# A change to a kernel

A Trainium2 kernel in Tile. Each change is traced through the code before it is run; then its result is given, and at the end why.

## The reference

~~~python
import jax, jax.numpy as jnp
from jax import lax
import numpy as np
D_MODEL = 1024
BATCH = 1
SEQ = 512
DEPTH = 2
D_MIX = D_MODEL
N_MIXERS = 4
D_GROUP = D_MIX // N_MIXERS
HEAD_DIM = 64
N_HEADS = D_GROUP // HEAD_DIM
CONF_KERNEL = 31
SHORT_KERNEL = 3
POOL_WINDOWS = (2, 4, 8, 16)
POOL_GROUP = D_GROUP // len(POOL_WINDOWS)
CHUNK = 128
D_FF = 2816
N_IN_PIECES = 8
D_IN = N_IN_PIECES * D_GROUP
FFN_RESIDUAL = 0.5
EPS = 1e-6
kernel_name = "hybrid_macaron_parallel_conv_pool_gmlp"
def rmsnorm(x, g):
    xf = x.astype(jnp.float32)
    y = xf * lax.rsqrt(jnp.mean(xf * xf, axis=-1, keepdims=True) + EPS)
    return (y * g.astype(jnp.float32)).astype(x.dtype)
def layernorm(x, g, b):
    xf = x.astype(jnp.float32)
    mu = jnp.mean(xf, axis=-1, keepdims=True)
    xc = xf - mu
    y = xc * lax.rsqrt(jnp.mean(xc * xc, axis=-1, keepdims=True) + EPS)
    return (y * g.astype(jnp.float32) + b.astype(jnp.float32)).astype(x.dtype)
def causal_depthwise_conv(x, w):
    k, c = w.shape
    return lax.conv_general_dilated(
        x, w[:, None, :].astype(x.dtype), window_strides=(1,), padding=[(k - 1, 0)],
        dimension_numbers=("NWC", "WIO", "NWC"), feature_group_count=c)
def swiglu(h, w1, w3, w2):
    return (jax.nn.silu(h @ w1) * (h @ w3)) @ w2
def conformer_conv(val, gate, conv_w, conv_b, ln_g, ln_b):
    y = val * jax.nn.sigmoid(gate)
    y = causal_depthwise_conv(y, conv_w) + conv_b
    return jax.nn.silu(layernorm(y, ln_g, ln_b))
def short_gated_conv(b_gate, c_gate, xv, conv_w):
    return b_gate * causal_depthwise_conv(c_gate * xv, conv_w)
def multiscale_pool(xp, pool_w, pool_scale):
    bsz, s, _ = xp.shape
    xf = xp.astype(jnp.float32)
    cs = jnp.cumsum(xf, axis=1)
    pos = jnp.arange(1, s + 1, dtype=jnp.float32)[:, None]
    outs = []
    for g, w in enumerate(POOL_WINDOWS):
        sl = slice(g * POOL_GROUP, (g + 1) * POOL_GROUP)
        c = cs[..., sl]
        lagged = jnp.pad(c, ((0, 0), (w, 0), (0, 0)))[:, :s]
        mean = (c - lagged) / jnp.minimum(pos, float(w))
        outs.append(mean - xf[..., sl])
    d = jnp.stack(outs, axis=2).astype(xp.dtype)
    y = jnp.einsum("bsgc,gcd->bsgd", d, pool_w).reshape(bsz, s, D_GROUP)
    return y * pool_scale
def chunked_spatial_gating(u, v, ln_g, ln_b, w_s, b_s):
    bsz, s, _ = v.shape
    v = layernorm(v, ln_g, ln_b)
    vc = v.reshape(bsz, s // CHUNK, CHUNK, N_HEADS, HEAD_DIM)
    mask = jnp.tril(jnp.ones((CHUNK, CHUNK), dtype=bool))
    ws = jnp.where(mask[None], w_s, 0.0).astype(v.dtype)
    mixed = jnp.einsum("hts,bnshc->bnthc", ws, vc) + b_s.T[None, None, :, :, None]
    return u * mixed.reshape(bsz, s, D_GROUP)
def setup_inputs(seed: int = 0) -> dict:
    key = jax.random.key(seed)
    ks = iter(jax.random.split(key, 32))
    def nrm(shape, scale):
        return jax.random.normal(next(ks), shape, dtype=jnp.float32) * scale
    def gain(shape):
        return 1.0 + nrm(shape, 0.02)
    L = DEPTH
    return {
        "x": nrm((BATCH, SEQ, D_MODEL), 1.0),
        "ffn1_norm": gain((L, D_MODEL)),
        "ffn1_w1": nrm((L, D_MODEL, D_FF), D_MODEL ** -0.5),
        "ffn1_w3": nrm((L, D_MODEL, D_FF), D_MODEL ** -0.5),
        "ffn1_w2": nrm((L, D_FF, D_MODEL), D_FF ** -0.5),
        "mix_norm": gain((L, D_MODEL)),
        "w_in": nrm((L, D_MODEL, D_IN), D_MODEL ** -0.5),
        "conf_conv_w": nrm((L, CONF_KERNEL, D_GROUP), CONF_KERNEL ** -0.5),
        "conf_conv_b": nrm((L, D_GROUP), 0.02),
        "conf_ln_g": gain((L, D_GROUP)),
        "conf_ln_b": nrm((L, D_GROUP), 0.02),
        "sconv_w": nrm((L, SHORT_KERNEL, D_GROUP), SHORT_KERNEL ** -0.5),
        "pool_w": nrm((L, len(POOL_WINDOWS), POOL_GROUP, POOL_GROUP), POOL_GROUP ** -0.5),
        "pool_scale": 1.0 + nrm((L, D_GROUP), 0.1),
        "gmlp_ln_g": gain((L, D_GROUP)),
        "gmlp_ln_b": nrm((L, D_GROUP), 0.02),
        "gmlp_w_s": nrm((L, N_HEADS, CHUNK, CHUNK), CHUNK ** -0.5),
        "gmlp_b_s": 1.0 + nrm((L, N_HEADS, CHUNK), 0.02),
        "w_out": nrm((L, D_MIX, D_MODEL), D_MIX ** -0.5),
        "ffn2_norm": gain((L, D_MODEL)),
        "ffn2_w1": nrm((L, D_MODEL, D_FF), D_MODEL ** -0.5),
        "ffn2_w3": nrm((L, D_MODEL, D_FF), D_MODEL ** -0.5),
        "ffn2_w2": nrm((L, D_FF, D_MODEL), D_FF ** -0.5),
        "final_norm": gain((D_MODEL,)),
    }
def reference(x, ffn1_norm, ffn1_w1, ffn1_w3, ffn1_w2, mix_norm, w_in,
              conf_conv_w, conf_conv_b, conf_ln_g, conf_ln_b, sconv_w,
              pool_w, pool_scale, gmlp_ln_g, gmlp_ln_b, gmlp_w_s, gmlp_b_s,
              w_out, ffn2_norm, ffn2_w1, ffn2_w3, ffn2_w2, final_norm):
    for l in range(DEPTH):
        h = rmsnorm(x, ffn1_norm[l])
        x = x + FFN_RESIDUAL * swiglu(h, ffn1_w1[l], ffn1_w3[l], ffn1_w2[l])
        h = rmsnorm(x, mix_norm[l])
        p = h @ w_in[l]
        a_val, a_gate, s_b, s_c, s_x, pool_in, g_u, g_v = jnp.split(p, N_IN_PIECES, axis=-1)
        y_a = conformer_conv(a_val, a_gate, conf_conv_w[l], conf_conv_b[l],
                             conf_ln_g[l], conf_ln_b[l])
        y_b = short_gated_conv(s_b, s_c, s_x, sconv_w[l])
        y_c = multiscale_pool(pool_in, pool_w[l], pool_scale[l])
        y_d = chunked_spatial_gating(g_u, g_v, gmlp_ln_g[l], gmlp_ln_b[l],
                                     gmlp_w_s[l], gmlp_b_s[l])
        mix = jnp.concatenate([y_a, y_b, y_c, y_d], axis=-1)
        x = x + mix @ w_out[l]
        h = rmsnorm(x, ffn2_norm[l])
        x = x + FFN_RESIDUAL * swiglu(h, ffn2_w1[l], ffn2_w3[l], ffn2_w2[l])
    return rmsnorm(x, final_norm)
_first_inputs = setup_inputs
def setup_inputs(seed=0):
    import zlib
    import numpy as np
    out = dict(_first_inputs(seed))
    spreads = {}
    factors = {'ffn1_norm': 4.308,
     'conf_conv_b': 4.563,
     'conf_ln_g': 7.921,
     'conf_ln_b': 8.0,
     'gmlp_ln_g': 8.0,
     'gmlp_ln_b': 8.0,
     'gmlp_b_s': 5.773,
     'ffn2_norm': 6.94,
     'final_norm': 2.905}
    for name, (base, spread) in spreads.items():
        noise = np.random.default_rng([zlib.crc32(name.encode()), seed]).standard_normal(out[name].shape)
        drawn = base * np.exp(spread * noise) if base else spread * noise
        out[name] = __import__('jax').numpy.asarray(drawn.astype(out[name].dtype))
    for name, factor in factors.items():
        out[name] = (out[name] * factor).astype(out[name].dtype)
    return out
_narrow_inputs = setup_inputs
def setup_inputs(seed=0):
    out = dict(_narrow_inputs(seed))
    wider = {'conf_ln_g': 5.04,
     'conf_ln_b': 4.92,
     'pool_scale': 6.75,
     'gmlp_ln_g': 5.46,
     'gmlp_ln_b': 5.35,
     'gmlp_b_s': 5.21,
     'final_norm': 3.28}
    for name, times in wider.items():
        mean = out[name].mean()
        out[name] = (mean + times * (out[name] - mean)).astype(out[name].dtype)
    return out
_drawn_inputs = setup_inputs
def setup_inputs(seed=0):
    import zlib
    import numpy as np
    out = dict(_drawn_inputs(seed))
    spreads = {}
    factors = {}
    for name, (base, spread) in spreads.items():
        noise = np.random.default_rng([zlib.crc32(name.encode()), seed]).standard_normal(out[name].shape)
        drawn = base * np.exp(spread * noise) if base else spread * noise
        out[name] = __import__('jax').numpy.asarray(drawn.astype(out[name].dtype))
    for name, factor in factors.items():
        out[name] = (out[name] * factor).astype(out[name].dtype)
    return out
~~~

## The kernel

This version passes the check below.

~~~python
from contextlib import ExitStack
import numpy as np
import concourse.bass as bass
import concourse.tile as tile
from concourse import mybir
from concourse._compat import with_exitstack
from concourse.masks import make_identity
F32 = mybir.dt.float32
F32R = mybir.dt.float32r
I32 = mybir.dt.int32
AF = mybir.ActivationFunctionType
ALU = mybir.AluOpType
P = 128
T = 512
D = 1024
KD = D // P
DFF = 2816
KF = DFF // P
DEPTH = 2
EPS = 1e-6
TAPS = 31
NB = T // P
C_N1, C_NM, C_N2 = 0, 8, 16
C_CW = 24
C_CB = C_CW + 2 * TAPS
C_CG = C_CB + 2
C_CBB = C_CG + 2
C_SW = C_CBB + 2
C_PS = C_SW + 6
C_LAYER = C_PS + 2
C_FN = DEPTH * C_LAYER
C_IW = C_FN + 8
C_R16 = C_IW + 2
C_ALL = C_R16 + 32
@with_exitstack
def trunk(ctx: ExitStack, tc: tile.TileContext, x, par, tab, w13, w2, wi, wg, wo, woa, out):
    nc = tc.nc
    V, S, G, PE = nc.vector, nc.scalar, nc.gpsimd, nc.tensor
    const = ctx.enter_context(tc.tile_pool(name="const", bufs=1))
    acts = ctx.enter_context(tc.tile_pool(name="acts", bufs=1))
    wts = ctx.enter_context(tc.tile_pool(name="wts", bufs=4))
    tmp = ctx.enter_context(tc.tile_pool(name="tmp", bufs=3))
    small = ctx.enter_context(tc.tile_pool(name="small", bufs=2))
    psm = ctx.enter_context(tc.tile_pool(name="psm", bufs=6, space=bass.MemoryType.PSUM))
    psx = ctx.enter_context(tc.tile_pool(name="psx", bufs=2, space=bass.MemoryType.PSUM))
    ones = const.tile([P, 4], F32, name="ones")
    V.memset(ones, 1.0)
    warm = const.tile([P, 4], F32, name="warm")
    S.activation(warm, ones, AF.Sigmoid)
    pt = const.tile([P, C_ALL], F32, name="pt")
    G.dma_start(pt, par)
    xt = [acts.tile([P, T], F32, name=f"x{k}", tag=f"x{k}") for k in range(KD)]
    first = [acts.tile([P, 2, 256], F32, name=f"wf{i}", tag=f"s{16 + i}h") for i in range(4)]
    for k in range(KD):
        nc.sync.dma_start(xt[k], x[k])
        if k % 2 == 0:
            c = slice(k * P, (k + 2) * P)
            nc.sync.dma_start(first[k // 2], w13[0, 0, :, :, c].rearrange("a p c -> p a c"))
    ident = const.tile([P, P], F32, name="ident")
    make_identity(nc, ident)
    mean_w = const.tile([P, P], F32, name="mean_w")
    V.memset(mean_w, 1.0 / 256.0)
    expo = const.tile([P, NB], F32, name="expo")
    V.memset(expo, -0.5)
    def load_w(src, ncol, name):
        raw = wts.tile([P, ncol], F32, tag="raw", name=f"raw_{name}")
        nc.sync.dma_start(raw, src)
        hi = wts.tile([P, ncol], F32R, tag="whi", name=f"whi_{name}")
        S.copy(hi, raw)
        lo = wts.tile([P, ncol], F32R, tag="wlo", name=f"wlo_{name}")
        V.tensor_tensor(lo, raw, hi.bitcast(F32), ALU.subtract)
        return hi, lo
    def mm3(ps, hi, lo, xh, xl, first, last):
        PE.matmul(ps, hi, xh, start=first, stop=False)
        PE.matmul(ps, hi, xl, start=False, stop=False)
        PE.matmul(ps, lo, xh, start=False, stop=last)
    def split(t, name, tag):
        hi = acts.tile([P, T], F32R, tag=f"{tag}h", name=f"{name}h")
        S.copy(hi, t)
        lo = acts.tile([P, T], F32R, tag=f"{tag}l", name=f"{name}l")
        V.tensor_tensor(lo, t, hi.bitcast(F32), ALU.subtract)
        return hi, lo
    def rsqrt(v, n, name):
        y = small.tile([P, n], F32, tag=f"ry{n}", name=f"ry_{name}")
        G.tensor_tensor(y, v, expo[:, 0:n], ALU.pow)
        return y
    def rstd_of(sqs, n, name, b0=0, nb=NB):
        ps = psx.tile([P, 512], F32, tag="aux", name=f"pst_{name}")
        for b in range(nb):
            for i, sq in enumerate(sqs):
                PE.matmul(
                    ps[:, b : b + 1], sq[:, (b0 + b) * P : (b0 + b + 1) * P], ones[:, 0:1],
                    start=(i == 0), stop=(i == len(sqs) - 1),
                )
        v = small.tile([P, nb], F32, tag=f"rv{nb}", name=f"rv_{name}")
        V.tensor_scalar(v, ps[:, 0:nb], 1.0 / n, EPS, ALU.mult, ALU.add)
        return rsqrt(v, nb, name)
    def spread(y, name, nb=NB):
        pr = psx.tile([P, T], F32, tag="aux", name=f"pr_{name}")
        for b in range(nb):
            PE.transpose(pr[:, b * P : (b + 1) * P], y[:, b : b + 1].broadcast_to([P, P]), ident)
        return pr
    def row(pr, name):
        r = small.tile([P, T], F32, tag="R", name=f"R_{name}", bufs=1)
        S.copy(r, pr)
        return r
    class Norm:
        def __init__(self, name, gcol):
            self.name, self.gcol, self.acc, self.h, self.l = name, gcol, None, [], []
        def gained(self, k):
            nm = f"{self.name}_{k}"
            g = pt[:, self.gcol + k : self.gcol + k + 1]
            hi = acts.tile([P, T], F32R, tag=f"gh{k}", name=f"gh_{nm}")
            S.activation(hi, xt[k], AF.Copy, scale=g)
            lo = acts.tile([P, T], F32R, tag=f"gl{k}", name=f"gl_{nm}")
            V.scalar_tensor_tensor(lo, xt[k], g, hi.bitcast(F32), ALU.mult, ALU.subtract)
            self.h.append(hi)
            self.l.append(lo)
        def square(self, k, c=slice(0, T)):
            sq = tmp.tile([P, T], F32, tag="sq", name=f"sq_{self.name}_{k}_{c.start}", bufs=2)
            S.activation(sq[:, c], xt[k][:, c], AF.Square)
            if self.acc is not None:
                V.tensor_tensor(sq[:, c], self.acc[:, c], sq[:, c], ALU.add)
            return sq
        def add(self, k):
            if self.gcol is not None:
                self.gained(k)
            self.acc = self.square(k)
        def stats(self):
            self.rc = rstd_of([self.acc], D, self.name)
        def finish(self):
            self.R = row(spread(self.rc, self.name), self.name)
    def ffn(f, nrm, nxt, name, start=False, end=False):
        ah, al = [], []
        held = []
        j0 = 1 if start else 0
        def up(j, p1, p3):
            h1 = tmp.tile([P, T], F32, tag="h1", name=f"h1_{name}{j}")
            V.tensor_tensor(h1, p1, nrm.R, ALU.mult)
            a = tmp.tile([P, T], F32, tag="a", name=f"a_{name}{j}")
            S.activation(a, h1, AF.Sigmoid)
            V.tensor_tensor(a, a, h1, ALU.mult)
            V.tensor_tensor(a, p3, a, ALU.mult)
            h, l = split(a, f"a_{name}{j}", f"s{j}")
            ah.append(h)
            al.append(l)
        for j in range(KF):
            p1 = psm.tile([P, T], F32, tag="mm", name=f"p1_{name}{j}")
            p3 = psm.tile([P, T], F32, tag="mm", name=f"p3_{name}{j}")
            if start and j == 0:
                ws = []
                for k in range(KD):
                    nrm.gained(k)
                    if k % 2 == 0:
                        i = k // 2
                        hi = acts.tile([P, 2, 256], F32R, name=f"wfh{i}", tag=f"s{16 + i}l")
                        S.copy(hi, first[i])
                        q, hl = divmod(i, 2)
                        lo = acts.tile([P, 2, 256], F32R, name=f"wfl{i}", tag=f"s{20 + q}{'hl'[hl]}")
                        V.tensor_tensor(lo, first[i], hi.bitcast(F32), ALU.subtract)
                    c = slice((k % 2) * P, (k % 2 + 1) * P)
                    for i, p in enumerate((p1, p3)):
                        mm3(p, hi[:, i, c], lo[:, i, c], nrm.h[k], nrm.l[k], k == 0, k == KD - 1)
                for k in range(KD):
                    nrm.acc = nrm.square(k)
            else:
                w1 = load_w(w13[f, j, 0], D, f"{name}a{j}")
                w3 = load_w(w13[f, j, 1], D, f"{name}b{j}")
                for w, p in ((w1, p1), (w3, p3)):
                    for k in range(KD):
                        c = slice(k * P, (k + 1) * P)
                        mm3(p, w[0][:, c], w[1][:, c], nrm.h[k], nrm.l[k], k == 0, k == KD - 1)
                    if j == j0 and p is p1:
                        nrm.stats()
            held.append((j, p1, p3))
            if j == j0:
                nrm.finish()
                half = small.tile([P, T], F32, tag="Rh", name=f"Rh_{name}", bufs=1)
                S.activation(half, nrm.R, AF.Copy, scale=0.5)
            if j >= j0:
                for h in held:
                    up(*h)
                held = []
        def down(m, p, c=slice(0, T)):
            d = tmp.tile([P, T], F32, tag="h1", name=f"d_{name}{m}_{c.start}")
            V.tensor_tensor(d[:, c], p, half[:, c], ALU.mult)
            V.tensor_tensor(xt[m][:, c], xt[m][:, c], d[:, c], ALU.add)
        for m in range(KD):
            parts = ((0, 8), (8, 16), (16, KF))
            ws = [load_w(w2[f, m, :, a * P : b * P], (b - a) * P, f"{name}c{m}_{a}") for a, b in parts]
            def weights(k):
                i = k // 8
                c = slice((k - 8 * i) * P, (k - 8 * i + 1) * P)
                return ws[i][0][:, c], ws[i][1][:, c]
            if end and m == KD - 1:
                tail = [Last(nxt, q) for q in range(2)]
                for q in range(2):
                    c = tail[q].c
                    p = psm.tile([P, 256], F32, tag="mm", name=f"p2_{name}{m}{q}")
                    for k in range(KF):
                        mm3(p, *weights(k), ah[k][:, c], al[k][:, c], k == 0, k == KF - 1)
                        if q == 1 and k == 7:
                            tail[0].stats()
                        if q == 1 and k == 14:
                            tail[0].finish()
                    down(m, p, c)
                tail[1].stats()
                tail[1].finish()
                break
            p = psm.tile([P, T], F32, tag="mm", name=f"p2_{name}{m}")
            for k in range(KF):
                mm3(p, *weights(k), ah[k], al[k], k == 0, k == KF - 1)
            down(m, p)
            nxt.add(m)
    class Last:
        def __init__(self, nrm, q):
            self.nrm, self.q, self.c = nrm, q, slice(q * 256, q * 256 + 256)
        def stats(self):
            sq = self.nrm.square(KD - 1, self.c)
            self.y = rstd_of([sq], D, f"{self.nrm.name}{self.q}", 2 * self.q, 2)
        def finish(self):
            q, c = self.q, self.c
            pr = spread(self.y, f"{self.nrm.name}{q}", 2)
            for i in range(KD // 2):
                o = acts.tile([P, 2, 256], F32, tag=f"g{'hl'[q]}{i}", name=f"o{q}{i}")
                for e in range(2):
                    k = 2 * i + e
                    V.scalar_tensor_tensor(
                        o[:, e], xt[k][:, c], pt[:, C_FN + k : C_FN + k + 1], pr[:, 0:256],
                        ALU.mult, ALU.mult,
                    )
                nc.sync.dma_start(out[2 * i : 2 * i + 2, :, c].rearrange("k p t -> p k t"), o)
    slot = [0]
    def scratch(name, dt=F32, shape=(P, T)):
        i = slot[0]
        slot[0] += 1
        j, hl = divmod(i, 2)
        return acts.tile(list(shape), dt, tag=f"s{j}{'hl'[hl]}", name=name)
    def mixers(l, nrm, nxt):
        base = l * C_LAYER
        nm = f"L{l}"
        slot[0] = 0
        def col(c):
            return pt[:, c : c + 1]
        tg, tw, tp = (scratch(f"tab{i}_{nm}") for i in range(3))
        ws = scratch(f"ws_{nm}", shape=(P, 4, P))
        def tables():
            for i, t in enumerate((tg, tw, tp)):
                nc.sync.dma_start(t, tab[l, i])
            G.affine_select(
                ws, tw.rearrange("p (h t) -> p h t", t=P),
                pattern=[[0, 4], [1, P]], compare_op=ALU.is_ge, fill=0.0, base=0, channel_multiplier=-1,
            )
        def proj(mt):
            w = load_w(wi[l, mt], D, f"{nm}i{mt}")
            p = psm.tile([P, T], F32, tag="mm", name=f"pi_{nm}{mt}")
            for k in range(KD):
                c = slice(k * P, (k + 1) * P)
                mm3(p, w[0][:, c], w[1][:, c], nrm.h[k], nrm.l[k], k == 0, k == KD - 1)
            return p
        ya = []
        for j in range(2):
            pg = proj(2 + j)
            if j == 0:
                nrm.stats()
            pv = proj(j)
            if j == 0:
                nrm.finish()
                R2 = small.tile([P, T], F32, tag="Rh", name=f"R2_{nm}", bufs=1)
                S.activation(R2, nrm.R, AF.Square)
            g = scratch(f"cg_{nm}{j}")
            V.tensor_tensor(g, pg, nrm.R, ALU.mult)
            S.activation(g, g, AF.Sigmoid)
            v = scratch(f"cv_{nm}{j}")
            V.tensor_tensor(v, pv, nrm.R, ALU.mult)
            V.tensor_tensor(v, v, g, ALU.mult)
            ya.append((v, g))
        tables()
        wgt = load_w(wg[l, :, 0:D], D, f"{nm}g0"), load_w(wg[l, :, D : 2 * D], D, f"{nm}g1")
        vn = []
        for bp in range(2):
            pv = psm.tile([P, 2, 256], F32, tag="mm", name=f"pgv_{nm}{bp}")
            for bb in range(2):
                b = 2 * bp + bb
                bs = slice(b * P, (b + 1) * P)
                for k in range(KD):
                    w = wgt[k // 4]
                    c = slice((k % 4) * 256, (k % 4 + 1) * 256)
                    o = pv[:, bb, :]
                    PE.matmul(o, nrm.h[k][:, bs], w[0][:, c], start=(k == 0), stop=False)
                    PE.matmul(o, nrm.h[k][:, bs], w[1][:, c], start=False, stop=False)
                    PE.matmul(o, nrm.l[k][:, bs], w[0][:, c], start=False, stop=(k == KD - 1))
            vt = scratch(f"gv_{nm}{bp}", shape=(P, 2, 256))
            st = small.tile([P, 2, 6], F32, tag="bst", name=f"bst_{nm}{bp}")
            mv = small.tile([P, 2, 2], F32, tag="bmv", name=f"bmv_{nm}{bp}")
            var = small.tile([P, 2], F32, tag="bva", name=f"bva_{nm}{bp}")
            for bb in range(2):
                b = 2 * bp + bb
                S.activation(vt[:, bb], pv[:, bb], AF.Copy, scale=nrm.rc[:, b : b + 1])
                V.bn_stats(st[:, bb], vt[:, bb])
                V.bn_aggr(mv[:, bb], st[:, bb])
            V.tensor_scalar_add(var, mv[:, :, 1], EPS)
            rs = rsqrt(var, 2, f"gl_{nm}{bp}")
            V.scalar_tensor_tensor(var, mv[:, :, 0], -1.0, rs, ALU.mult, ALU.mult)
            for bb in range(2):
                S.activation(
                    vt[:, bb], vt[:, bb], AF.Identity, bias=var[:, bb : bb + 1], scale=rs[:, bb : bb + 1]
                )
            V.tensor_tensor(vt, vt, tg[:, None, 0:256].broadcast_to([P, 2, 256]), ALU.mult)
            V.tensor_tensor(vt, vt, tg[:, None, 256:512].broadcast_to([P, 2, 256]), ALU.add)
            vn.append(vt)
        mix = {}
        def pool(j):
            pp = proj(10 + j)
            xp = scratch(f"px_{nm}{j}")
            V.tensor_tensor(xp, pp, nrm.R, ALU.mult)
            bufs = [scratch(f"pw_{nm}{j}{i}") for i in range(2)]
            cur = xp
            for i, w in enumerate((1, 2) if j == 0 else (1, 2, 4, 8)):
                nx = bufs[i % 2]
                if i < (1 if j == 0 else 3):
                    S.copy(nx[:, 0:w], cur[:, 0:w])
                    V.tensor_tensor(nx[:, w:], cur[:, w:], cur[:, : T - w], ALU.add)
                else:
                    S.copy(nx[0:64], cur[0:64])
                    S.copy(nx[64:P, 0:w], cur[64:P, 0:w])
                    V.tensor_tensor(nx[64:P, w:], cur[64:P, w:], cur[64:P, : T - w], ALU.add)
                cur = nx
            d = bufs[0]
            n = slice(0, 16)
            V.tensor_tensor(d[:, n], cur[:, n], pt[:, C_R16 + 16 * j : C_R16 + 16 * j + 16], ALU.mult)
            V.tensor_tensor(d[:, n], d[:, n], xp[:, n], ALU.subtract)
            V.scalar_tensor_tensor(d[:, 16:], cur[:, 16:], col(C_IW + j), xp[:, 16:], ALU.mult, ALU.subtract)
            return d
        def pooled(j, d):
            py = psx.tile([P, T], F32, tag="aux", name=f"py_{nm}{j}")
            PE.matmul(py, tp[:, 256 + j * P : 256 + (j + 1) * P], d, start=True, stop=True)
            hi = scratch(f"yc_{nm}{j}h", F32R)
            S.activation(hi, py, AF.Copy, scale=col(base + C_PS + j))
            lo = scratch(f"yc_{nm}{j}l", F32R)
            V.scalar_tensor_tensor(lo, py, col(base + C_PS + j), hi.bitcast(F32), ALU.mult, ALU.subtract)
            mix[4 + j] = hi, lo
        def split2(t, name):
            hi = scratch(f"{name}h", F32R)
            S.copy(hi, t)
            lo = scratch(f"{name}l", F32R)
            V.tensor_tensor(lo, t, hi.bitcast(F32), ALU.subtract)
            return hi, lo
        def sconv(j, between):
            pc = proj(6 + j)
            c = scratch(f"sc_{nm}{j}")
            S.copy(c, pc)
            px = proj(8 + j)
            between()
            V.tensor_tensor(c, px, c, ALU.mult)
            V.tensor_tensor(c, c, R2, ALU.mult)
            acc = scratch(f"sa_{nm}{j}")
            for kk in range(3):
                cw = col(base + C_SW + j * 3 + 2 - kk)
                if kk == 0:
                    S.activation(acc, c, AF.Copy, scale=cw)
                else:
                    V.scalar_tensor_tensor(
                        acc[:, kk:], c[:, : T - kk], cw, acc[:, kk:], ALU.mult, ALU.add
                    )
            pb = proj(4 + j)
            V.tensor_tensor(acc, pb, acc, ALU.mult)
            V.tensor_tensor(acc, acc, nrm.R, ALU.mult)
            mix[2 + j] = split2(acc, f"yb_{nm}{j}")
        def gating(j):
            pu = proj(12 + j)
            u = scratch(f"gu_{nm}{j}")
            V.tensor_tensor(u, pu, nrm.R, ALU.mult)
            pm = psx.tile([P, T], F32, tag="aux", name=f"pm_{nm}{j}")
            for b in range(NB):
                for hh in range(2):
                    h = 2 * j + hh
                    PE.matmul(
                        pm[hh * 64 : (hh + 1) * 64, b * P : (b + 1) * P],
                        vn[b // 2][:, b % 2, h * 64 : (h + 1) * 64],
                        ws[:, h, :],
                        start=True, stop=True,
                    )
            y = scratch(f"yd_{nm}{j}")
            V.tensor_tensor(
                y.rearrange("p (n t) -> p n t", t=P), pm.rearrange("p (n t) -> p n t", t=P),
                tp[:, None, j * P : (j + 1) * P].broadcast_to([P, NB, P]), ALU.add,
            )
            V.tensor_tensor(y, y, u, ALU.mult)
            mix[6 + j] = split2(y, f"yd_{nm}{j}")
        ds = [pool(j) for j in range(2)]
        for j in range(2):
            sconv(j, lambda: pooled(j, ds[j]))
        for j in range(2):
            gating(j)
        pw = {}
        def part(m, ks, w, off, first, last):
            for i, k in enumerate(ks):
                c = slice((off + i) * P, (off + i + 1) * P)
                mm3(pw[m], w[0][:, c], w[1][:, c], *mix[k], first and i == 0, last and i == len(ks) - 1)
        def ready(m):
            pw[m] = psm.tile([P, T], F32, tag="mm", name=f"po_{nm}{m}")
            w = wr.pop(m, None) or load_w(wo[l, m], 768, f"{nm}o{m}")
            part(m, (4, 5, 2, 3, 6, 7), w, 0, True, False)
        wr = {}
        for m in range(3):
            ready(m)
        wr[3] = load_w(wo[l, 3], 768, f"{nm}o3")
        for kk in range(TAPS):
            for j in range(2):
                v, acc = ya[j]
                cw = col(base + C_CW + j * TAPS + TAPS - 1 - kk)
                if kk == 0:
                    S.activation(acc, v, AF.Identity, bias=col(base + C_CB + j), scale=cw)
                else:
                    V.scalar_tensor_tensor(acc[:, kk:], v[:, : T - kk], cw, acc[:, kk:], ALU.mult, ALU.add)
        pmn = psx.tile([P, T], F32, tag="aux", name=f"pmn_{nm}")
        for j in range(2):
            PE.matmul(pmn, mean_w, ya[j][1], start=(j == 0), stop=(j == 1))
        ready(3)
        sqs = []
        for j in range(2):
            V.tensor_tensor(ya[j][1], ya[j][1], pmn, ALU.subtract)
            S.activation(ya[j][0], ya[j][1], AF.Square)
            sqs.append(ya[j][0])
        rc = rstd_of(sqs, 256, f"cl_{nm}")
        ready(4)
        pr = spread(rc, f"cl_{nm}")
        ready(5)
        for j in range(2):
            y, sg = ya[j][1], ya[j][0]
            g, b = col(base + C_CG + j), col(base + C_CBB + j)
            V.tensor_tensor(y, y, pr, ALU.mult)
            S.activation(sg, y, AF.Sigmoid, bias=b, scale=g)
            V.tensor_scalar(y, y, g, b, ALU.mult, ALU.add)
            V.tensor_tensor(y, y, sg, ALU.mult)
            mix[j] = split2(y, f"ya_{nm}{j}")
        wa = [load_w(woa[l, i], D, f"{nm}oa{i}") for i in range(2)]
        def done(m):
            part(m, (0, 1), wa[m // 4], 2 * (m % 4), False, True)
            V.tensor_tensor(xt[m], pw[m], xt[m], ALU.add)
            nxt.add(m)
        for m in (0, 1, 2):
            done(m)
        ready(6)
        done(3)
        done(4)
        ready(7)
        for m in (5, 6, 7):
            done(m)
    ctx.enter_context(tc.manual_schedule(engines={mybir.EngineType.PE}))
    nrm = Norm("n0", C_N1)
    for l in range(DEPTH):
        base = l * C_LAYER
        nx = Norm(f"m{l}", base + C_NM)
        ffn(2 * l, nrm, nx, f"f{l}a", start=l == 0)
        nrm, nx = nx, Norm(f"b{l}", base + C_N2)
        mixers(l, nrm, nx)
        nrm = nx
        nx = Norm(f"a{l + 1}", base + C_LAYER + C_N1 if l + 1 < DEPTH else None)
        ffn(2 * l + 1, nrm, nx, f"f{l}b", end=l + 1 == DEPTH)
        nrm = nx
def _lay_out(a):
    f = {k: np.asarray(v) for k, v in a.items()}
    L = DEPTH
    def cols(v):
        return v.reshape(-1, P).T
    par = np.zeros((P, C_ALL), np.float32)
    tab = np.zeros((L, 3, P, T), np.float32)
    for l in range(L):
        b = l * C_LAYER
        par[:, b + C_N1 : b + C_N1 + 8] = cols(f["ffn1_norm"][l])
        par[:, b + C_NM : b + C_NM + 8] = cols(f["mix_norm"][l])
        par[:, b + C_N2 : b + C_N2 + 8] = cols(f["ffn2_norm"][l])
        par[:, b + C_CW : b + C_CW + 2 * TAPS] = (
            f["conf_conv_w"][l].reshape(TAPS, 2, P).transpose(2, 1, 0).reshape(P, -1)
        )
        par[:, b + C_CB : b + C_CB + 2] = cols(f["conf_conv_b"][l])
        par[:, b + C_CG : b + C_CG + 2] = cols(f["conf_ln_g"][l])
        par[:, b + C_CBB : b + C_CBB + 2] = cols(f["conf_ln_b"][l])
        par[:, b + C_SW : b + C_SW + 6] = (
            f["sconv_w"][l].reshape(3, 2, P).transpose(2, 1, 0).reshape(P, -1)
        )
        par[:, b + C_PS : b + C_PS + 2] = cols(f["pool_scale"][l])
        tab[l, 0, :, 0:256] = f["gmlp_ln_g"][l][None]
        tab[l, 0, :, 256:512] = f["gmlp_ln_b"][l][None]
        tab[l, 2, :, 0:256] = (
            np.repeat(f["gmlp_b_s"][l], 64, axis=0).reshape(2, P, P).transpose(1, 0, 2).reshape(P, -1)
        )
        tab[l, 1] = f["gmlp_w_s"][l].transpose(2, 0, 1).reshape(P, -1)
        pw = tab[l, 2, :, 256:512].reshape(P, 2, P)
        for g in range(4):
            r = slice((g % 2) * 64, (g % 2) * 64 + 64)
            pw[r, g // 2, r] = f["pool_w"][l, g]
    par[:, C_FN : C_FN + 8] = cols(f["final_norm"])
    for j, (wa, wb) in enumerate(((2, 4), (8, 16))):
        for r, w in ((slice(0, 64), wa), (slice(64, P), wb)):
            par[r, C_IW + j] = 1.0 / w
            par[r, C_R16 + 16 * j : C_R16 + 16 * j + 16] = 1.0 / np.minimum(np.arange(1, 17), w)
    def up(w):
        return w.reshape(KD, P, KF, P).transpose(2, 1, 0, 3).reshape(KF, P, D)
    def tiles(w, m):
        k = w.shape[0] // P
        return w.reshape(k, P, m, P).transpose(2, 1, 0, 3).reshape(m, P, k * P)
    w13, w2 = [], []
    for l in range(L):
        for n in ("ffn1", "ffn2"):
            w13.append(np.stack([up(f[f"{n}_w1"][l]), up(f[f"{n}_w3"][l])], axis=1))
            w2.append(tiles(f[f"{n}_w2"][l], KD))
    wi = np.stack([tiles(f["w_in"][l][:, : 14 * P], 14) for l in range(L)])
    wg = np.stack(
        [f["w_in"][l][:, 14 * P :].reshape(KD, P, 256).transpose(1, 0, 2).reshape(P, -1) for l in range(L)]
    )
    wt = np.stack([tiles(f["w_out"][l], KD) for l in range(L)]).reshape(L, KD, P, KD, P)
    wo = wt[:, :, :, [4, 5, 2, 3, 6, 7]].reshape(L, KD, P, 768)
    woa = wt[:, :, :, 0:2].reshape(L, 2, 4, P, 256).transpose(0, 1, 3, 2, 4).reshape(L, 2, P, D)
    xT = f["x"].reshape(T, KD, P).transpose(1, 2, 0)
    c = np.ascontiguousarray
    return {
        "x": c(xT), "par": par, "tab": tab, "w13": c(np.stack(w13)), "w2": c(np.stack(w2)),
        "wi": c(wi), "wg": c(wg), "wo": c(wo), "woa": c(woa),
    }
def kernel(**inputs):
    import concourse.bacc as bacc
    from concourse.bass_utils import run_bass_kernel_spmd
    arrays = _lay_out(inputs)
    nc = bacc.Bacc("TRN2", target_bir_lowering=False, num_devices=1)
    args = [
        nc.dram_tensor(n, a.shape, mybir.dt.from_np(a.dtype), kind="ExternalInput").ap()
        for n, a in arrays.items()
    ]
    args.append(nc.dram_tensor("out", (KD, P, T), F32, kind="ExternalOutput").ap())
    with tile.TileContext(nc) as tc:
        trunk(tc, *args)
    r = run_bass_kernel_spmd(nc, [arrays], core_ids=[0])
    got = r.results[0]["out"]
    return np.ascontiguousarray(got.transpose(2, 0, 1).reshape(1, T, D))
~~~

## The check

Each version is built for the chip and then run in the instruction-level simulator with its race detector on. The run must end, and the outputs must be finite and agree with the reference within bounds. A version can fail by a data race, a semaphore race, a deadlock, NaN or inf, wrong values, a read of memory that it has not written, or a refusal by the build. The simulator fills memory that was never written with NaN and refuses most reads of bytes that still belong to an earlier tile. Tile gives a tile its slot at its first write; tiles of one tag take their slots in the order in which the code first writes them, while other ready work may be reordered; a deadlock over slots is found when the kernel is built.

## Change 1, to the kernel above

~~~diff
--- before.py
+++ after.py
@@ -20,6 +20,8 @@
 EPS = 1e-6
 TAPS = 31
 NB = T // P
+WARM = 12
+OUT_ORDER = (0, 1, 6, 2, 3, 7, 4, 5)
 C_N1, C_NM, C_N2 = 0, 8, 16
 C_CW = 24
 C_CB = C_CW + 2 * TAPS
@@ -43,12 +45,14 @@
     small = ctx.enter_context(tc.tile_pool(name="small", bufs=2))
     psm = ctx.enter_context(tc.tile_pool(name="psm", bufs=6, space=bass.MemoryType.PSUM))
     psx = ctx.enter_context(tc.tile_pool(name="psx", bufs=2, space=bass.MemoryType.PSUM))
+    mean_w = const.tile([P, P], F32, name="mean_w")
+    V.memset(mean_w, 1.0 / 256.0)
     ones = const.tile([P, 4], F32, name="ones")
     V.memset(ones, 1.0)
     warm = const.tile([P, 4], F32, name="warm")
     S.activation(warm, ones, AF.Sigmoid)
-    pt = const.tile([P, C_ALL], F32, name="pt")
-    G.dma_start(pt, par)
+    gain = const.tile([P, KD], F32, name="gain")
+    nc.sync.dma_start(gain, par[:, C_N1 : C_N1 + KD])
     xt = [acts.tile([P, T], F32, name=f"x{k}", tag=f"x{k}") for k in range(KD)]
     first = [acts.tile([P, 2, 256], F32, name=f"wf{i}", tag=f"s{16 + i}h") for i in range(4)]
     for k in range(KD):
@@ -56,10 +60,10 @@
         if k % 2 == 0:
             c = slice(k * P, (k + 2) * P)
             nc.sync.dma_start(first[k // 2], w13[0, 0, :, :, c].rearrange("a p c -> p a c"))
+    pt = const.tile([P, C_ALL], F32, name="pt")
+    nc.sync.dma_start(pt, par)
     ident = const.tile([P, P], F32, name="ident")
     make_identity(nc, ident)
-    mean_w = const.tile([P, P], F32, name="mean_w")
-    V.memset(mean_w, 1.0 / 256.0)
     expo = const.tile([P, NB], F32, name="expo")
     V.memset(expo, -0.5)
     def load_w(src, ncol, name):
@@ -109,23 +113,24 @@
             self.name, self.gcol, self.acc, self.h, self.l = name, gcol, None, [], []
         def gained(self, k):
             nm = f"{self.name}_{k}"
-            g = pt[:, self.gcol + k : self.gcol + k + 1]
+            g = (gain if self.gcol == C_N1 else pt)[:, self.gcol + k : self.gcol + k + 1]
             hi = acts.tile([P, T], F32R, tag=f"gh{k}", name=f"gh_{nm}")
             S.activation(hi, xt[k], AF.Copy, scale=g)
             lo = acts.tile([P, T], F32R, tag=f"gl{k}", name=f"gl_{nm}")
             V.scalar_tensor_tensor(lo, xt[k], g, hi.bitcast(F32), ALU.mult, ALU.subtract)
             self.h.append(hi)
             self.l.append(lo)
-        def square(self, k, c=slice(0, T)):
-            sq = tmp.tile([P, T], F32, tag="sq", name=f"sq_{self.name}_{k}_{c.start}", bufs=2)
-            S.activation(sq[:, c], xt[k][:, c], AF.Square)
+        def square(self, k):
+            sq = tmp.tile([P, T], F32, tag="sq", name=f"sq_{self.name}_{k}", bufs=2)
+            S.activation(sq, xt[k], AF.Square)
             if self.acc is not None:
-                V.tensor_tensor(sq[:, c], self.acc[:, c], sq[:, c], ALU.add)
-            return sq
+                V.tensor_tensor(sq, self.acc, sq, ALU.add)
+            self.acc = sq
         def add(self, k):
             if self.gcol is not None:
-                self.gained(k)
-            self.acc = self.square(k)
+                with tc.high_priority(offset=300):
+                    self.gained(k)
+            self.square(k)
         def stats(self):
             self.rc = rstd_of([self.acc], D, self.name)
         def finish(self):
@@ -133,7 +138,7 @@
     def ffn(f, nrm, nxt, name, start=False, end=False):
         ah, al = [], []
         held = []
-        j0 = 1 if start else 0
+        j0 = 1
         def up(j, p1, p3):
             h1 = tmp.tile([P, T], F32, tag="h1", name=f"h1_{name}{j}")
             V.tensor_tensor(h1, p1, nrm.R, ALU.mult)
@@ -148,7 +153,9 @@
             p1 = psm.tile([P, T], F32, tag="mm", name=f"p1_{name}{j}")
             p3 = psm.tile([P, T], F32, tag="mm", name=f"p3_{name}{j}")
             if start and j == 0:
-                ws = []
+                pd = psx.tile([P, T], F32, tag="aux", name="pd")
+                for i in range(WARM):
+                    PE.matmul(pd[:, 0:P], mean_w, mean_w, start=True, stop=True)
                 for k in range(KD):
                     nrm.gained(k)
                     if k % 2 == 0:
@@ -162,7 +169,7 @@
                     for i, p in enumerate((p1, p3)):
                         mm3(p, hi[:, i, c], lo[:, i, c], nrm.h[k], nrm.l[k], k == 0, k == KD - 1)
                 for k in range(KD):
-                    nrm.acc = nrm.square(k)
+                    nrm.square(k)
             else:
                 w1 = load_w(w13[f, j, 0], D, f"{name}a{j}")
                 w3 = load_w(w13[f, j, 1], D, f"{name}b{j}")
@@ -216,8 +223,9 @@
         def __init__(self, nrm, q):
             self.nrm, self.q, self.c = nrm, q, slice(q * 256, q * 256 + 256)
         def stats(self):
-            sq = self.nrm.square(KD - 1, self.c)
-            self.y = rstd_of([sq], D, f"{self.nrm.name}{self.q}", 2 * self.q, 2)
+            sq = tmp.tile([P, T], F32, tag="sq", name=f"sq_{self.nrm.name}{self.q}", bufs=2)
+            S.activation(sq[:, self.c], xt[KD - 1][:, self.c], AF.Square)
+            self.y = rstd_of([self.nrm.acc, sq], D, f"{self.nrm.name}{self.q}", 2 * self.q, 2)
         def finish(self):
             q, c = self.q, self.c
             pr = spread(self.y, f"{self.nrm.name}{q}", 2)
@@ -393,19 +401,18 @@
             sconv(j, lambda: pooled(j, ds[j]))
         for j in range(2):
             gating(j)
-        pw = {}
-        def part(m, ks, w, off, first, last):
-            for i, k in enumerate(ks):
-                c = slice((off + i) * P, (off + i + 1) * P)
-                mm3(pw[m], w[0][:, c], w[1][:, c], *mix[k], first and i == 0, last and i == len(ks) - 1)
-        def ready(m):
-            pw[m] = psm.tile([P, T], F32, tag="mm", name=f"po_{nm}{m}")
-            w = wr.pop(m, None) or load_w(wo[l, m], 768, f"{nm}o{m}")
-            part(m, (4, 5, 2, 3, 6, 7), w, 0, True, False)
-        wr = {}
-        for m in range(3):
-            ready(m)
-        wr[3] = load_w(wo[l, 3], 768, f"{nm}o3")
+        pw, wr = {}, {}
+        def fetch(m):
+            wr[m] = load_w(wo[l, m], 768, f"{nm}o{m}")
+        def part(m, i):
+            if m not in pw:
+                pw[m] = psm.tile([P, T], F32, tag="mm", name=f"po_{nm}{m}")
+            for e in range(2):
+                k = 2 * i + e
+                c = slice(k * P, (k + 1) * P)
+                mm3(pw[m], wr[m][0][:, c], wr[m][1][:, c], *mix[(4, 5, 2, 3, 6, 7)[k]], k == 0, False)
+        for m in range(4):
+            fetch(m)
         for kk in range(TAPS):
             for j in range(2):
                 v, acc = ya[j]
@@ -414,19 +421,26 @@
                     S.activation(acc, v, AF.Identity, bias=col(base + C_CB + j), scale=cw)
                 else:
                     V.scalar_tensor_tensor(acc[:, kk:], v[:, : T - kk], cw, acc[:, kk:], ALU.mult, ALU.add)
+        for m, i in ((0, 0), (0, 1), (1, 0), (1, 1), (0, 2), (1, 2), (2, 0)):
+            part(m, i)
         pmn = psx.tile([P, T], F32, tag="aux", name=f"pmn_{nm}")
         for j in range(2):
             PE.matmul(pmn, mean_w, ya[j][1], start=(j == 0), stop=(j == 1))
-        ready(3)
+        for m, i in ((2, 1), (2, 2), (3, 0)):
+            part(m, i)
         sqs = []
         for j in range(2):
             V.tensor_tensor(ya[j][1], ya[j][1], pmn, ALU.subtract)
             S.activation(ya[j][0], ya[j][1], AF.Square)
             sqs.append(ya[j][0])
         rc = rstd_of(sqs, 256, f"cl_{nm}")
-        ready(4)
+        fetch(4)
+        for m, i in ((3, 1), (3, 2)):
+            part(m, i)
         pr = spread(rc, f"cl_{nm}")
-        ready(5)
+        fetch(5)
+        for m, i in ((4, 0), (4, 1), (4, 2), (5, 0), (5, 1), (5, 2)):
+            part(m, i)
         for j in range(2):
             y, sg = ya[j][1], ya[j][0]
             g, b = col(base + C_CG + j), col(base + C_CBB + j)
@@ -436,18 +450,18 @@
             V.tensor_tensor(y, y, sg, ALU.mult)
             mix[j] = split2(y, f"ya_{nm}{j}")
         wa = [load_w(woa[l, i], D, f"{nm}oa{i}") for i in range(2)]
-        def done(m):
-            part(m, (0, 1), wa[m // 4], 2 * (m % 4), False, True)
-            V.tensor_tensor(xt[m], pw[m], xt[m], ALU.add)
+        for m in OUT_ORDER:
+            if m > 5:
+                fetch(m)
+                for i in range(3):
+                    part(m, i)
+            for k in range(2):
+                c = slice((2 * (m % 4) + k) * P, (2 * (m % 4) + k + 1) * P)
+                w = wa[m // 4]
+                mm3(pw[m], w[0][:, c], w[1][:, c], *mix[k], False, k == 1)
+            with tc.high_priority(offset=300):
+                V.tensor_tensor(xt[m], pw[m], xt[m], ALU.add)
             nxt.add(m)
-        for m in (0, 1, 2):
-            done(m)
-        ready(6)
-        done(3)
-        done(4)
-        ready(7)
-        for m in (5, 6, 7):
-            done(m)
     ctx.enter_context(tc.manual_schedule(engines={mybir.EngineType.PE}))
     nrm = Norm("n0", C_N1)
     for l in range(DEPTH):
~~~

### Trace

**Step 1. Inventory, in the diff's order.**
- Constants: `WARM = 12`, `OUT_ORDER = (0, 1, 6, 2, 3, 7, 4, 5)`.
- Const pool: `mean_w` moves first. A new `gain` [128, 8] is loaded by sync DMA. `pt` is loaded after the `xt` and `first` DMAs, on sync instead of gpsimd.
- `gained`: the scale comes from `gain` when `gcol == C_N1`, else from `pt`.
- `square`: full width only, and it stores `self.acc` itself.
- `add`: `gained` runs under `high_priority`.
- `ffn`: `j0 = 1` always. `pd` (tag `aux`) takes 12 warm matmuls.
- `Last.stats`: own `sq` tile (tag `sq`), and `rstd_of` on two tiles.
- Mixer output: `fetch`, `part(m, i)`, new interleaving over `psm` and `wts`, final loop over `OUT_ORDER`.

**Step 2. `gain` and `pt`.** Is every byte read written first? `nc.sync.dma_start(gain, par[:, C_N1 : C_N1 + KD])` fills 8 columns. `Norm("n0", C_N1)` has gcol 0 and reads columns 0..7. The other norms have gcol 8, 16, `C_LAYER`, `C_LAYER + 8` and `C_LAYER + 16`, none of them 0, so they read `pt`. The last has gcol `None` and skips `gained`. `pt` is written before any of its reads in program order, and Tile draws the dependency. Growth is 32 bytes per partition.

**Step 3. Warm matmuls.** `PE.matmul(pd[:, 0:P], mean_w, mean_w, start=True, stop=True)` uses SBUF fp32 operands and a PSUM output of 512 bytes, inside one bank. `V.memset(mean_w, ...)` precedes it. Nothing reads `pd`, so its `aux` slot is free after the twelfth matmul. Nothing is added to useful sums.

**Step 4. `j0 = 1` everywhere.** Do the banks suffice? At j = 0, `p1` and `p3` take two `mm` slots and stay in `held`. At j = 1 two more are taken, four of six. `nrm.stats()` follows `p1` of j = 1, `nrm.finish()` sets `nrm.R`, and `up` runs for j = 0 and 1. Trip j = 2 takes the remaining two, and j = 3 waits on banks whose `up` reads do not depend on later PE work. Weights: two `load_w` per trip fill the four slots at j = 1, and trip 2 waits on matmuls already issued. `up` appends `ah` in order 0, 1, 2, ..., 21. No cycle.

**Step 5. `Last.stats` and tag `sq`, two slots.** `nrm.acc` (k = 6) stays live to the q = 1 statistics. The q = 0 tile takes the other slot, released after its `rstd_of` matmuls. The q = 1 tile then needs a slot. Slots come from a free pool, so it takes q = 0's, and those matmuls come earlier in PE order. Reads cover columns 0..255 for q = 0 and 256..511 for q = 1, exactly those each `S.activation(sq[:, self.c], ...)` wrote. Each PSUM column finishes its two-matmul group before the next starts, so the bank-wide bit clear of a `start` harms no open group. The sum `acc + sq` equals the earlier one.

**Step 6. Mixer weights and banks.** `fetch(0..3)` fills four `wts` slots. `fetch(4)` needs `wr[0]`, last read by `part(0, 2)`, earlier on PE. `fetch(5)` needs `wr[1]`, last read by `part(1, 2)`. `wa[0]` and `wa[1]` need `wr[2]` and `wr[3]`, both finished by `part(3, 2)`. `fetch(6)` takes `wr[4]`'s slot, `fetch(7)` takes `wr[5]`'s. PSUM: `pw[0..5]` hold all six banks. `pw[6]` is first written on the third trip, after m = 0 and m = 1 are evacuated. `pw[7]` then uses the other. No cycle.

**Step 7. Accumulation content.** `part(m, i)` covers k = 2i, 2i + 1, with `mix[(4, 5, 2, 3, 6, 7)[k]]` against column block k, matching the host's `wt[:, :, :, [4, 5, 2, 3, 6, 7]]`. `start` is set only at k = 0, which is always each m's first part. Other m's use other banks. The tail uses `wa[m // 4]` at block `2 * (m % 4) + k`: for m = 6, `wa[1]` blocks 4 and 5; for m = 5, blocks 2 and 3. That matches `woa`. So `xt[m]` is right after the residual add.

**Step 8. `OUT_ORDER` and `nxt.add`.** Does anything depend on the order in which `add` is called? The sum of squares does not. `gained(k)` does: it ends with `self.h.append(hi)` and `self.l.append(lo)`, onto lists started as `[], []`. The position is therefore the call number, not k. By hand:
- call 0, m = 0: `h[0]` = chunk 0
- call 1, m = 1: `h[1]` = chunk 1
- call 2, m = 6: `h[2]` = chunk 6
- call 3, m = 2: `h[3]` = chunk 2
- call 4, m = 3: `h[4]` = chunk 3
- call 5, m = 7: `h[5]` = chunk 7
- call 6, m = 4: `h[6]` = chunk 4
- call 7, m = 5: `h[7]` = chunk 5

The gain column and the tag `gh{k}` follow the true k, so each tile is right in itself; only its list position is off.

**Step 9. The consumer.** This Norm is `b{l}`, passed to `ffn(2 * l + 1, nrm, nx, ...)`. There `mm3(p, w[0][:, c], w[1][:, c], nrm.h[k], nrm.l[k], ...)` takes `c = slice(k * P, (k + 1) * P)`. The host's `up(w)` lays D rows k*128..k*128+127 of `w1` into block k. So block 2 multiplies chunk 6, block 3 chunk 2, and so on: six of eight contraction blocks meet the wrong activations. Could a line reorder the lists? `__init__` and `gained` keep their list form, and `ffn` indexes by plain k. Nothing in the host layout changes. The other norms are filled by `for m in range(KD)` or `for k in range(KD)`, in order, so both second FFNs are the ones hit.

**Step 10. Size of the effect.** `h @ w1` and `h @ w3` become essentially unrelated sums of similar size, since the weights are random draws. With `ffn2_norm` scaled by 6.94, the second FFN branch is a large part of `x`, in both layers. The output stays finite, because every tile is initialised and sigmoid is bounded.

**Step 11. `high_priority`.** It changes urgency only. Rewriting `gh{k}` still needs the old readers done, and those PE reads (projections, or the FFN up phase) come earlier in PE order. The reordered V add still carries its dependency on `pw[m]`.

**Step 12. Weighing.** Space, slots, banks and operand rules close in steps 2 to 7 and 11. The certain fault on every schedule is the permuted `h` and `l` lists of steps 8 and 9. Nothing found stops the build or the run earlier, so the forecast is a completed run with finite but wrong outputs.

Verdict before the run: it gives wrong values (chance of passing: 3 in 100).

### Result

The version gave wrong values.

~~~text
output 0 (1, 512, 1024): relative error 1.293e+00 (under 2e-2 is asked for); farthest at (0, 398, 369): -12.04791259765625 for 5.584404945373535
~~~

## Trying a fix

Steps 8 and 9 found this fault. The message's relative error 1.293e+00 against 2e-2 is the product of chunks misplaced by the appends in `gained`. The element (0, 398, 369), with -12.04791259765625 for 5.584404945373535, is only the farthest one.

~~~diff
--- before.py
+++ after.py
@@ -111,5 +111,5 @@
     class Norm:
         def __init__(self, name, gcol):
-            self.name, self.gcol, self.acc, self.h, self.l = name, gcol, None, [], []
+            self.name, self.gcol, self.acc, self.h, self.l = name, gcol, None, {}, {}
         def gained(self, k):
             nm = f"{self.name}_{k}"
@@ -119,6 +119,6 @@
             lo = acts.tile([P, T], F32R, tag=f"gl{k}", name=f"gl_{nm}")
             V.scalar_tensor_tensor(lo, xt[k], g, hi.bitcast(F32), ALU.mult, ALU.subtract)
-            self.h.append(hi)
-            self.l.append(lo)
+            self.h[k] = hi
+            self.l[k] = lo
         def square(self, k):
             sq = tmp.tile([P, T], F32, tag="sq", name=f"sq_{self.name}_{k}", bufs=2)
~~~

Keys now follow the true chunk, so `nrm.h[k]` meets weight block k while `OUT_ORDER` stays. All printed readers index by a k from 0 to 7, and each such key is filled. Tiles, tags and counts are unchanged. The second FFN now waits on chunks in another order, but all are produced by earlier PE work. The remaining risk is a second value fault hidden by the first error. Chance of passing: 95 in 100.

The patched version passed the check.

The pass confirms that lookup by chunk cures the fault; the patched version was not run on a chip. It gives up no part of the change: `OUT_ORDER` and the priorities stay. One detail of the forecast is false, "all are produced by earlier PE work": `S.activation` and `V.scalar_tensor_tensor` write these tiles, after PE work that comes earlier. No other place needs mending.

## Why change 1 failed

The rule comes from the code: `ffn` reads `nrm.h[k]` and `nrm.l[k]` as D chunk k, because `up(w)` on the host puts the rows of chunk k in column block k. Before the change the append was safe because `done(m)` ran in the order 0 to 7. A chip would be harmed too: the wrong operands are built into the instructions.

The trace in hindsight. The forecast before the run was right, and for the real cause. Step 8 decided it by listing the eight calls; step 9 tied the positions to the host layout, and its count of six mismatched blocks recounts correctly.

One false detail stands in step 4: "two `load_w` per trip fill the four slots at j = 1". That holds for three of the four FFNs. With `start=True`, trip 0 uses `first` and calls no `load_w`, so trip 1 makes the first two loads and trip 2 fills the four. The conclusion of no cycle is unaffected.

The patched version keeps the warm matmuls, `j0 = 1`, the two-tile statistics, the bank rotation and `high_priority`, so its pass settles those doubts for the simulator.

To carry over. When a loop that fills a list by `append` gets a new visiting order, write out position against index and check every consumer that subscripts the list by the original index.
